# A change to a kernel

A Trainium2 kernel in Tile. Each change is traced through the code before it is run; then its result is given, and at the end why.

## The inputs

From the reference program:

~~~python
D_MODEL = 1024
BATCH = 1
SEQ = 512
DEPTH = 1
DEC_BATCH = 8
DEC_SEQ = 4
PAST_LEN = 4096
PAGE_SIZE = 128
D_MIX = D_MODEL
D_CONV = D_MIX // 2
CONV_W = 3
N_HEADS = 8
HEAD_DIM = (D_MIX - D_CONV) // N_HEADS
N_KV = 2
N_REP = N_HEADS // N_KV
ROT_DIM = HEAD_DIM // 4
ROPE_THETA = 500000.0
N_IDX_HEADS = 8
D_IDX = 64
IDX_ROT = D_IDX // 4
K_TOP = 256
Q_BLOCK = 128
D_FF = 128 * ((8 * D_MODEL // 3 + 127) // 128)
EPS = 1e-6
IN_WIDTHS = (D_CONV, D_CONV, D_CONV, N_HEADS * HEAD_DIM, N_KV * HEAD_DIM, N_KV * HEAD_DIM,
             N_IDX_HEADS * D_IDX, D_IDX, N_IDX_HEADS)
N_IN = sum(IN_WIDTHS)
kernel_name = "hymba_conv_dsa_macaron_step"
_first_inputs = setup_inputs
_narrow_inputs = setup_inputs
~~~

The reference program's inputs, by name, type and shape:

~~~text
x_prompt: float32 [1, 512, 1024]
x_sample: float32 [8, 4, 1024]
cache_k: float32 [1, 320, 128, 2, 64]
cache_v: float32 [1, 320, 128, 2, 64]
cache_idx_k: float32 [1, 320, 128, 64]
cache_conv: float32 [1, 8, 2, 512]
page_table: int32 [8, 32]
ffn1_norm: float32 [1, 1024]
ffn1_w_gate: float32 [1, 1024, 2816]
ffn1_w_up: float32 [1, 1024, 2816]
ffn1_w_down: float32 [1, 2816, 1024]
mix_norm: float32 [1, 1024]
w_in: float32 [1, 1024, 2888]
conv_w: float32 [1, 3, 512]
conv_b: float32 [1, 512]
q_norm: float32 [1, 64]
k_norm: float32 [1, 64]
w_out: float32 [1, 1024, 1024]
ffn2_norm: float32 [1, 1024]
ffn2_w_gate: float32 [1, 1024, 2816]
ffn2_w_up: float32 [1, 1024, 2816]
ffn2_w_down: float32 [1, 2816, 1024]
~~~

## The kernel

This version passes the check below. Parts that the changes do not touch are left out, as marked.

~~~python
import heapq
from contextlib import ExitStack
import numpy as np
import concourse.bass as bass
from concourse import mybir
F32 = mybir.dt.float32
F32R = mybir.dt.float32r
BF16 = mybir.dt.bfloat16
F16 = mybir.dt.float16
I32 = mybir.dt.int32
I16 = mybir.dt.int16
U16 = mybir.dt.uint16
AF = mybir.ActivationFunctionType
ALU = mybir.AluOpType
AX = mybir.AxisListType
PSUM = bass.MemoryType.PSUM
D, DFF, NS, NP = 1024, 2816, 32, 512
T = NS + NP
HT = T // 2
HALVES = ((0, HT), (HT, T))
TILES = ((0, NS + 256), (NS + 256, T))
KC = D // 128
EPS = 1e-6
BLOCKS = [(0, 8), (8, 16), (16, 22)]
BIG = 1e30
FILL = -1.5e38
TAKEN = -3.0e38
K_P, K_S = 128, 256
NSEG, NEXT = 1024, 32
SCW = NSEG + NEXT
KV = 4
F1 = 0.8
F2 = 3.6
DEEP = 2
WARM = (28, 8, 4, 0)
ORDER = '0102132435465767'
FIRST = 5000
SQ = ''
GN = ''
SADD = 1
# ... lines 41 to 47 stand in the diff
START = 13
RATIO = 1.5
ON_ACT = ('qT', 'qiT', 'qbi', 'kiT')
# ... lines 51 to 58 stand in the diff
PLAN2 = {'s': (0, 14.75), 'c': (16, 8.66), 'D': (47, 0.11), 'P': (44, 7.25), 'w': (135, 10.89)}
C_Q, C_K, C_QI, C_KI = 1536, 2048, 2304, 2816
IDX_SCALE = float(np.float32(64 ** -0.5 * 8 ** -0.5))
def host_consts():
    p = np.arange(128)
    c = {}
    half = 8
    inv = np.power(np.float32(500000.0), -np.arange(half, dtype=np.float32) * np.float32(2.0 / 16))
    pos = np.zeros((5, 128), np.float32)
    pos[0] = 4096 + p % 4
    for i in range(4):
        pos[1 + i] = 128 * i + p
    ang = (pos[:, :, None] * inv[None, None, :]).astype(np.float32).astype(np.float64)
    cs = np.concatenate([np.cos(ang), np.cos(ang), -np.sin(ang), np.sin(ang)], axis=-1)
    cs = cs.transpose(1, 0, 2).reshape(128, 5 * 32)
    tri = np.where(p[None, :] <= p[:, None], 0.0, FILL)
    bp, jh, rr, b2, t = p // 32, (p // 16) % 2, (p // 8) % 2, (p // 4) % 2, p % 4
    e = np.arange(NEXT)
    eb, es = e // 4, e % 4
    valid = ((jh == 0) & (rr == 0))[:, None] & (eb[None, :] == (2 * bp + b2)[:, None]) & (es[None, :] <= t[:, None])
    vfill = np.where(valid, 0.0, FILL)
    q2, r2, t2, h2 = p // 64, (p // 32) % 2, (p // 8) % 4, p % 8
    oneh = (np.arange(8)[None, :] == h2[:, None]).astype(np.float64)
    m16 = np.arange(16)
    pat = ((m16 // 8)[None, :] == r2[:, None]) & (((m16 // 4) % 2)[None, :] == q2[:, None]) & ((m16 % 4)[None, :] == t2[:, None])
    need = np.where(p % 32 == 2, 2.0 * K_S - 4.0 * SCW, K_S)
    quarter = 4.0 ** np.arange(8)
    offs = np.stack([quarter, 2 * quarter, 0.5 - 3 * quarter], axis=1).reshape(1, 24)
    search = np.concatenate([need[:, None], np.broadcast_to([1.0, 1.0, -1.0], (128, 3)), np.broadcast_to(offs, (128, 24))], axis=1)
    c["main"] = np.concatenate([np.eye(128), cs, tri, np.tile(np.eye(NS), (4, 1)), valid, vfill, oneh, pat, search, (p % 4)[:, None]], axis=1).astype(np.float32)
    col = np.arange(NSEG)
    spos = (16 * jh + rr)[:, None] + 2 * (col // 128)[None, :] + 32 * (col % 128)[None, :]
    npos = np.concatenate([spos, np.broadcast_to(4096 + es, (128, NEXT))], axis=1)
    selb = np.zeros((128, 4, 128))
    for k in range(4):
        selb[:32, k, :] = (np.arange(32)[:, None] == ((2 * k + q2) * 4 + t2)[None, :])
    c["late"] = selb.reshape(128, 512).astype(np.float32)
    c["pos"] = (8191 - npos).astype(np.int16)
    sel = np.zeros((128, 2, 2, 2, 128))
    b4, tt = p // 32, p % 4
    for s in range(2):
        b = 4 * s + b4
        for a in range(2):
            for r in range(2):
                row = 32 * (b // 2) + 16 * a + 8 * r + 4 * (b % 2) + tt
                sel[row, s, a, r, p] = 1.0
    c["half"] = sel.reshape(128, 1024).astype(np.float16)
    return c
_C = host_consts()
NMAIN = _C["main"].shape[1]
class Trunk:
    def __init__(self, tc, ins, outs):
        self.tc, self.nc, self.i, self.o = tc, tc.nc, ins, outs
        self.pin = False
        self.held = []
        self.streams = {}
        self.slot = 0
        self.busy = self.running = None
        self.done = set()
    def mm(self, *args, **kw):
        ins = self.nc.tensor.matmul(*args, **kw)
        return self.tc.keep_in_program_order(ins) if self.pin else ins
    def tp(self, *args):
        ins = self.nc.tensor.transpose(*args)
        return self.tc.keep_in_program_order(ins) if self.pin else ins
    def wunit(self, name):
        return self.ps.tile([128, 2, 512], F32, name=name, tag="w", bufs=2)
    def sunit(self, name):
        return self.ps.tile([128, 512], F32, name=name, tag="s", bufs=1)
    def funit(self, name):
        return self.ps.tile([128, 512], F32, name=name, tag="f", bufs=2)
    def tunit(self, name):
        return self.ps.tile([128, 512], F32, name=name, tag="t", bufs=1)
    def copy(self, key, out, in_):
        if key in ON_ACT:
            self.nc.scalar.activation(out, in_, AF.Copy)
        else:
            self.nc.vector.tensor_copy(out, in_)
    def stream(self, srcs, n, m, kind="", slot=None):
        nc = self.nc
        if slot is None:
            slot, self.slot = self.slot, (self.slot + 1) % 3
        st = self.sp.tile([128, n * m], F32, name="wst", tag="wst", bufs=WB)
        stv = st.rearrange("p (a b) -> p a b", a=n)
# ... lines 143 to 146 left out
        nc.scalar.activation(hi, st, AF.Copy)
        self.streams[kind] = self.streams.get(kind, 0) + 1
        if kind in ON_POOL and self.streams[kind] % ON_POOL[kind] == 0:
            nc.gpsimd.tensor_tensor(lo, st, hi.bitcast(F32), op=ALU.subtract)
        else:
            nc.vector.tensor_sub(lo, st, hi.bitcast(F32))
# ... lines 153 to 169 left out
    def fmm(self, name, parts, act, n):
        wh, wl = parts
        ah, al = act
        for c0, c1 in HALVES:
            u = self.funit(name)
            for k in range(n):
                for j, (a, b) in enumerate(((wh, ah), (wh, al), (wl, ah))):
                    self.mm(u[:, :HT], a[:, k, :], b[:, k, c0:c1], start=k == 0 and j == 0, stop=k == n - 1 and j == 2)
# ... lines 178 to 227 left out
    def ffn(self, wg, wu, wd, done, late=False):
# ... lines 229 to 244 left out
        with self.tc.tile_pool(name="ffn", bufs=1) as fp:
            for f0, f1 in BLOCKS:
# ... lines 247 to 249 left out
                for f in range(f0, f1):
# ... lines 251 to 259 left out
                    else:
                        G = self.wunit("G")
# ... lines 262 to 264 left out
                    U = self.wunit("U")
# ... lines 266 to 273 left out
                for c in range(KC):
                    parts = self.stream(lambda stv: [(stv, wdv[:, f0:f1, c * 128:(c + 1) * 128])], nf, 128)
                    if end and c == KC - 1:
                        for i, (c0, c1) in enumerate(TILES):
                            Y = self.wunit("Y")
# ... lines 279 to 284 left out
                    else:
                        Y = self.wunit("Y")
# ... lines 287 to 321 left out
    def begin_units(self):
        nc, tc, i = self.nc, self.tc, self.i
        with tc.tile_pool(name="init", bufs=1) as ip, tc.high_priority(offset=FIRST):
# ... lines 325 to 335 left out
            def weights(w, n):
                slot, self.slot = self.slot, (self.slot + 1) % 3
                ts = [self.sp.tile([128, KC, 128], F32, name="wst", tag="wst", bufs=WB)]
# ... lines 339 to 344 left out
            def flip(t):
                _, n = self.ntile(t)
                for h in range(2):
                    flips[t, h] = (self.funit("xT") if t != 1 else self.wunit("xT")[:, 0]).rearrange("p (a b) -> p a b", a=4)
# ... lines 349 to 366 left out
            def parts(hf, c0, c1):
                for c in range(c0, c1):
                    for ins in self.split_act(c, self.par[:, c:c + 1], slice(*TILES[hf])):
                        pin(ins)
# ... lines 371 to 415 left out
            G, U = self.wunit("G"), self.wunit("U")
# ... lines 417 to 458 left out
    def nat(self, i, wparts, m):
# ... lines 460 to 462 left out
        for ws in wparts:
            for k in range(ws[-1].shape[1]):
                if i:
                    wh, wl = ws[0][:, k, :], ws[1][:, k, :]
                    for a, b in ((self.xh, wh), (self.xh, wl), (self.xl, wh)):
                        self.mm(u[:, :m], a[:, n // 3, c0:c0 + rows], b, start=n == 0, stop=n == 3 * KC - 1)
# ... lines 469 to 471 left out
                else:
                    j = 32 * (n % 4)
                    self.mm(u[j:j + 32, :m], self.xs[:, n, :], ws[-1][:, k, :], start=n < 4, stop=n >= KC - 4)
# ... lines 475 to 480 left out
        for c, tag in ((0, "nq"), (256, "nk")):
            w = min(m - c, 256)
            if w > 0:
                t = self.np_.tile([128, 4 if c == 0 else 2, 64], F32, name="part", tag=tag, bufs=NQB if c == 0 else NKB).rearrange("p a b -> p (a b)")
                self.nc.scalar.activation(t[:, :w], u[:, c:c + w], AF.Copy)
                self.mm(v[:NS, c:c + w], self.fold, t[:, :w], start=True, stop=True)
# ... lines 487 to 530 left out
    def idx_group(self, g, i, parts, depth=0):
# ... lines 532 to 539 left out
        if i == 0:
# ... lines 541 to 543 left out
            def turn():
# ... lines 545 to 547 left out
                for rr in range(2):
                    self.copy("qbi", self.qbi[64 * rr:64 * rr + 64, :, rr, :, 4 * g:4 * g + 4],
                                          w[64 * rr:64 * rr + 64, :128].rearrange("p (h b t) -> p b t h", h=4, b=8))
# ... lines 551 to 615 left out
    def key_transpose(self, kn, name):
        w = self.wunit("KTp")
# ... lines 618 to 620 left out
        kt = self.ktp.tile([128, 1024], F32, name=name, tag="KT", bufs=KTB)
        self.nc.scalar.activation(kt, wf, AF.Copy)
        return kt
    def sample_scores(self, mp):
        nc = self.nc
        selb = mp.tile([128, 512], F32, name="selb", tag="flip", bufs=1)
# ... lines 627 to 629 left out
        def head_weights():
            u = self.sunit("wsel")
            for bp in range(4):
                self.mm(u[:, bp * 8:(bp + 1) * 8], selb[:NS, bp * 128:(bp + 1) * 128], self.wi[:NS, 0, :],
# ... lines 634 to 642 left out
        def headsum(out, S, bp, jh):
            self.mm(out, wm[:, bp, jh, :], S, start=True, stop=True)
        sc = self.sc
        kts, SS = {}, {}
        def keys(n, b2):
# ... lines 648 to 650 left out
            kts[n, b2] = self.key_transpose(kn, "kt")
        def scores(n):
            bp = n % 4
            w = self.wunit("ssc")
            for hf in range(2):
                for b2 in range(2):
                    self.mm(w[64 * b2:64 * b2 + 64, hf, :], self.qbi[:, 2 * bp + b2].rearrange("p r t h -> p (r t h)"),
                            kts[n, b2][:, hf * 512:(hf + 1) * 512], start=True, stop=True)
# ... lines 659 to 691 left out
        u = self.wunit("sxp")[:, 0, :]
        for bp in range(4):
            for b2 in range(2):
                self.mm(u[64 * b2:64 * b2 + 64, bp * NEXT:(bp + 1) * NEXT],
                                 self.qbi[:, 2 * bp + b2].rearrange("p r t h -> p (r t h)"), self.kix, start=True, stop=True)
        nc.scalar.activation(sx, u[:, :4 * NEXT].rearrange("p (a b) -> p a b", a=4), AF.Relu)
        u = self.wunit("sxh")[:, 0, :]
# ... lines 699 to 795 left out
    def sample_queries(self):
        for g in range(2):
            self.nc.vector.tensor_copy(self.qbd[64 * g:64 * g + 64, :, g].rearrange("p b c t -> p c b t"),
                                       self.qT[64 * g:64 * g + 64, :, :NS].rearrange("p c (b t) -> p c b t", b=8))
    def prompt_scores(self, pool):
        nc = self.nc
        for j in (2, 1, 3):
# ... lines 803 to 805 left out
            for hp in range(4):
                w = self.wunit("isc")
                for s in range(2):
                    self.mm(w[:, s, :N], self.qiT[64 * s:64 * s + 64, hp, q0:q0 + 128], self.kiT[64 * s:64 * s + 64, :N],
# ... lines 810 to 827 left out
        nc = self.nc
        for j in (2, 1, 3):
            W = self.pw[j]
            self.until(("scores", j), scores)
            for r in range(K_P // 8):
                m8 = pool.tile([128, 8], F32, name="m8", tag="m8", bufs=2)
                nc.vector.max(m8, W)
                nc.vector.match_replace(W, m8, W, TAKEN)
                yield
            nc.vector.tensor_scalar(W, W, -2.0e38, -BIG, op0=ALU.is_gt, op1=ALU.mult)
            self.done.add(("select", j))
            yield
    def conv(self, cs, pool, early=False):
        nc = self.nc
        par = self.par
        w_in = self.i["w_in"][0]
        act = (self.xh, self.xl)
        if cs[0] == 0:
            self.cst = pool.tile([128, 4, 18], F32, name="cst")
            self.ccT = pool.tile([128, 4, 8, 2], F32, name="ccTs")
            self.R2 = self.sm.tile([128, T], F32, name="R2", tag="sq", bufs=1)
            nc.gpsimd.tensor_tensor(self.R2, self.R, self.R, op=ALU.mult)
            cc = pool.tile([128, T], F32, name="cc", tag="gc", bufs=1)[:16, :512]
            nc.scalar.dma_start(cc, self.i["cache_conv"].rearrange("o b j c -> (o b j) c"))
            u = self.tunit("ccT")
            for k in range(4):
                self.tp(u[:, k * 16:(k + 1) * 16], cc[:, k * 128:(k + 1) * 128], self.ident[:16, :16])
            nc.vector.tensor_copy(self.ccT.rearrange("p c b j -> p (c b j)"), u[:, :64])
        st, R2 = self.cst, self.R2
        def product(name, c0, use):
            wh, wl = self.cols(w_in, c0, 128, kind="conv", slot=2 if early and self.groups else None)
            for a, b in HALVES:
                u = self.tunit(name) if early else self.funit(name)
                n = 0
                for k in range(KC):
                    for x, y in ((wh, self.xh), (wh, self.xl), (wl, self.xh)):
                        self.mm(u[:, :HT], x[:, k, :], y[:, k, a:b], start=n == 0, stop=n == 3 * KC - 1)
                        n += 1
                        if early and n in (8, 16):
                            yield
                use(slice(a, b), u[:, :HT])
                if early or a:
                    yield
        for c in cs:
            us = pool.tile([128, 8, 6], F32, name="us", tag="us", bufs=1)
            gc = pool.tile([128, T], F32, name="gc", tag="gc", bufs=1)
            yield from product("gc", 512 + c * 128, lambda hs, w: nc.vector.tensor_mul(gc[:, hs], w, R2[:, hs]))
            nc.gpsimd.tensor_copy(us[:, :, 0:2], self.ccT[:, c])
            ue = gc[:, NS - 2:]
            def gated(hs, w):
                if hs.start == 0:
                    nc.vector.tensor_mul(us[:, :, 2:6], w[:, :NS].rearrange("p (b t) -> p b t", b=8),
                                         gc[:, :NS].rearrange("p (b t) -> p b t", b=8))
                    nc.gpsimd.memset(ue[:, 0:2], 0.0)
                    nc.vector.tensor_mul(gc[:, NS:HT], w[:, NS:], gc[:, NS:HT])
                else:
                    nc.vector.tensor_mul(gc[:, HT:], w, gc[:, HT:])
            yield from product("hc", 1024 + c * 128, gated)
            y = self.y[c]
            yp, ys = y[:, NS:], y[:, :NS].rearrange("p (b t) -> p b t", b=8)
            def wj(j):
                return par[:, 24 + 4 * j + c:25 + 4 * j + c]
            bcol = par[:, 36 + c:37 + c]
            nc.scalar.activation(yp, ue[:, 0:NP], AF.Identity, scale=wj(0), bias=bcol)
            nc.scalar.activation(ys, us[:, :, 0:4], AF.Identity, scale=wj(0), bias=bcol)
            for j in (1, 2):
                nc.vector.scalar_tensor_tensor(yp, ue[:, j:j + NP], wj(j), yp, op0=ALU.mult, op1=ALU.add)
                nc.vector.scalar_tensor_tensor(ys, us[:, :, j:j + 4], wj(j), ys, op0=ALU.mult, op1=ALU.add)
            (nc.gpsimd if YRP else nc.vector).tensor_tensor(y, y, self.R, op=ALU.mult)
            nc.gpsimd.tensor_copy(st[:, c, 0:2], ue[:, NP:NP + 2])
            nc.gpsimd.tensor_copy(st[:, c, 2:18].rearrange("p (b j) -> p b j", b=8), us[:, :, 4:6])
            yield from product("gb", c * 128, lambda hs, w: nc.vector.tensor_mul(y[:, hs], w, y[:, hs]))
        if cs[-1] < 3:
            return
        u = self.funit("cstT")
        for c in range(4):
            self.tp(u[:18, c * 128:(c + 1) * 128], st[:, c, :], self.ident)
        so = pool.tile([128, T], F32, name="cso", tag="gc", bufs=1)[:18, :512]
        nc.scalar.activation(so, u[:18, :], AF.Copy)
        nc.sync.dma_start(self.o["conv_prompt"].rearrange("o b j c -> (o b j) c"), so[0:2, :])
# ... lines 908 to 929 stand in the diff
            self.mm(w[:, rr, :], self.sel[:, st, q // 2, rr, :],
                                  self.bias[:, 512 * (q % 2):512 * (q % 2) + 512], start=alone, stop=True)
    def lgt(self, q, name):
        return self.lgp.tile([128, 1024], F32, name=name, tag=f"L{q}", bufs=1)
    def new_logits(self):
        return [self.lgt(q, f"L{q}") for q in range(4)]
    def raw_logits(self, st):
        self.L = {0: self.new_logits()}
        for q in range(4):
            w = yield from self.qk(st, q, False)
            self.nc.scalar.activation(self.L[0][q], w.rearrange("p a b -> p (a b)"), AF.Copy)
    def logits_end(self, st, L, mx, ap):
        nc = self.nc
        Lx = ap.tile([128, NEXT], F32, name="Lx", tag="Lx", bufs=2)
        u = self.wunit("lgx")[:, 0, :]
        for b4 in range(4):
            self.mm(u[32 * b4:32 * b4 + 32, :NEXT], self.qbd[:, 4 * st + b4].rearrange("p g c t -> p (g c t)"),
                             self.kT[:, :NS], start=True, stop=False)
        self.mm(u[:, :NEXT], self.sel[:, st, 0, 0, :], self.bias[:, NSEG:], start=False, stop=True)
        nc.vector.tensor_scalar(Lx, u[:, :NEXT], 0.125, None, op0=ALU.mult, op1=ALU.max, accum_out=mx[:, 4:5])
        nm = ap.tile([128, 1], F32, name="nm", tag="nm", bufs=2)
        nc.vector.tensor_reduce(nm, mx, axis=AX.X, op=ALU.max, negate=True)
        sums = ap.tile([128, 5], F32, name="sums", tag="sums", bufs=2)
        for q in range(4):
            nc.scalar.activation(L[q], L[q], AF.Exp, bias=nm, accum_out=sums[:, q:q + 1])
        nc.scalar.activation(Lx, Lx, AF.Exp, bias=nm, accum_out=sums[:, 4:5])
        rs = ap.tile([128, 1], F32, name="rs", tag="rs", bufs=2)
        nc.vector.tensor_reduce(rs, sums, axis=AX.X, op=ALU.add)
        nc.vector.reciprocal(rs, rs)
        return Lx, rs
    def pv_new(self, Lx, O, ap):
        nc = self.nc
        u = self.wunit("PxT")
        self.tp(u[:NEXT, 0, :128], Lx, self.ident)
        px = ap.tile([NEXT, 128], F32, name="px", tag="px", bufs=1)
        nc.vector.tensor_copy(px, u[:NEXT, 0, :128])
        for b4 in range(4):
            self.mm(O[32 * b4:32 * b4 + 32, :128], px[:, 32 * b4:32 * b4 + 32], self.vn[:NS, 0, :],
                             start=True, stop=False)
    def pv(self, st, q, L, O, ap):
        nc = self.nc
        vs = [self.gather(self.kvp, self.i["cache_v"], 1024, self.ik[:, q, 4 * st + b4:4 * st + b4 + 1], "cvn", "kv", KV)
              for b4 in range(4)]
        w = self.wunit("PT")
        wf = w.rearrange("p a b -> p (a b)")
        for c in range(8):
            self.tp(wf[:, c * 128:(c + 1) * 128], L[q][:, c * 128:(c + 1) * 128], self.ident)
        pt = ap.tile([128, 8, 128], F32, name="PTs", tag="PTs", bufs=1)
        nc.scalar.activation(pt.rearrange("p a b -> p (a b)"), wf, AF.Copy)
        for c in range(8):
            r = 2 * (c % 4) + c // 4
            for b4 in range(4):
                self.mm(O[32 * b4:32 * b4 + 32, :128], pt[:, c, 32 * b4:32 * b4 + 32],
                                 vs[b4][:, r * 128:(r + 1) * 128], start=False, stop=q == 3 and c == 7)
    def pv_end(self, st, O, rs, ap):
        nc = self.nc
        On = ap.tile([128, 128], F32, name="On", tag="On", bufs=1)
        nc.scalar.activation(On, O[:, :128], AF.Copy, scale=rs)
        u = self.wunit("OT")[:, 0, :]
        self.tp(u[:, :128], On, self.ident)
        for g in range(2):
            gs = slice(64 * g, 64 * g + 64)
            nc.vector.tensor_copy(self.qT[gs, :, 16 * st:16 * st + 16].rearrange("p c (b t) -> p c b t", b=4),
                                  u[gs, :128].rearrange("p (b g c t) -> p g c b t", b=4, g=2, c=4)[:, g])
    def sample_attend(self, ap):
        nc = self.nc
        L0 = self.L[0]
        mx = [ap.tile([128, 5], F32, name="mx", tag="mx", bufs=2) for _ in range(2)]
        for q in range(4):
            w = self.wunit("lgb")
            self.qk_bias(0, q, w, True)
            nc.vector.tensor_tensor_reduce(L0[q], w.rearrange("p a b -> p (a b)"), L0[q], 0.125, -3.0e38,
                                           op0=ALU.add, op1=ALU.max, accum_out=mx[0][:, q:q + 1])
        Lx, rs = self.logits_end(0, L0, mx[0], ap)
        O = self.tunit("O")
        self.pv_new(Lx, O, ap)
        yield
        L1 = []
        for q in range(4):
            self.pv(0, q, L0, O, ap)
# ... lines 1010 to 1026 left out
    def prompt_softmax(self, j, ch, ap):
# ... lines 1028 to 1032 left out
        for s in (0, 2, 1, 3):
# ... lines 1034 to 1036 left out
            self.mm(w[:, :N], self.qT[gs, 2 * ch + c, q0:q0 + 128], self.kT[gs, NS:NS + N], start=True, stop=True)
# ... lines 1038 to 1051 left out
    def prompt_values(self, j, ch, P, ap):
# ... lines 1053 to 1055 left out
        for kt in range(j + 1):
# ... lines 1057 to 1061 left out
            for g in range(2):
                gs = slice(64 * g, 64 * g + 64)
                self.mm(O[gs, :256], self.vn[:, kt + 1, gs], pt[:, 256 * g:256 * g + 256], start=kt == 0, stop=kt == j)
# ... lines 1065 to 1153 left out
    def mixer(self):
        nc, tc, i = self.nc, self.tc, self.i
        self.idx_cols = [([(0, C_QI, 256)], 256), ([(0, C_QI + 256, 328)], 328, KS, (2, 0, 1))]
        with tc.tile_pool(name="mid", bufs=1) as mp:
# ... lines 1158 to 1163 left out
            self.qbd = mp.tile([128, 8, 2, 4, 4], F32, name="qbd")
            nc.gpsimd.memset(self.qbd, 0.0)
            with tc.tile_pool(name="ktp", bufs=1) as self.ktp, tc.tile_pool(name="lgt", bufs=1) as self.lgp, \
                    ExitStack() as left, ExitStack() as r1, ExitStack() as r2:
                sp = r1.enter_context(tc.tile_pool(name="sel", bufs=1, side="right"))
                self.np_ = r2.enter_context(tc.tile_pool(name="nat", bufs=1, side="right"))
                sb_es = ExitStack()
                sb = sb_es.enter_context(tc.tile_pool(name="selb", bufs=1))
# ... lines 1172 to 1239 left out
                def logits():
                    self.until("asked", gens["Q"])
                    yield from self.raw_logits(0)
# ... lines 1243 to 1247 left out
                for n, g in dict(A=index(), B=index_rest(), S=scores(), I=prompt_scores(), V=self.sample_select(sp), Q=queries(),
                                 K=keys(), L=logits(), P=attend(), D=select(), c=conv(), e=early_conv()).items():
# ... lines 1250 to 1270 left out
    def run(self):
        tc, nc = self.tc, self.nc
        with ExitStack() as es:
# ... lines 1274 to 1277 left out
            self.sp = es.enter_context(tc.tile_pool(name="sp", bufs=1))
# ... lines 1279 to 1323 left out
def kernel(**inputs):
# ... lines 1325 to 1328 left out
    arrays, ins, outs = {}, {}, {}
    given = {n: np.ascontiguousarray(inputs[n]) for n in _INS}
    given.update({"c_" + k: v for k, v in _C.items()})
    for n, a in given.items():
        arrays["in_" + n] = a
        ins[n] = nc.dram_tensor("in_" + n, a.shape, mybir.dt.from_np(a.dtype), kind="ExternalInput").ap()
    for n, shape in _OUTS:
        outs[n] = nc.dram_tensor("out_" + n, shape, F32, kind="ExternalOutput").ap()
    with tile.TileContext(nc, schedule_with_timeline_sim=True) as tc:
        Trunk(tc, ins, outs).run()
    r = run_bass_kernel_spmd(nc, [arrays], core_ids=[0])
    return tuple(r.results[0]["out_" + n] for n, _ in _OUTS)
~~~

## The check

Each version is built for the chip and then run in the instruction-level simulator with its race detector on. The run must end, and the outputs must be finite and agree with the reference within bounds. A version can fail by a data race, a semaphore race, a deadlock, NaN or inf, wrong values, a read of memory that it has not written, or a refusal by the build. The simulator fills memory that was never written with NaN and refuses most reads of bytes that still belong to an earlier tile. Tile gives a tile its slot at its first write; tiles of one tag take their slots in the order in which the code first writes them, while other ready work may be reordered; a deadlock over slots is found when the kernel is built. The race detector takes semaphore waits and drains, with what follows from them, as order. Queue order serves between TensorE's matmuls and transposes, except in the row-tile case below; on another engine it does not order a compute instruction's write after an earlier compute instruction's read, whatever the distance. It also counts as data races, when nothing orders them, two engines on one PSUM bank and 32-partition quadrant, reads included; two matmuls from different row tiles of one tiling mode into one bank and quadrant; and two Pool instructions in which different Q7 cores both read or both write the same 16 partitions, the cores being counted from each operand's start partition. A wait on an engine's compute instruction covers its earlier compute instructions. Most reads of SBUF or PSUM bytes last written under another tensor's name are refused, padding included.

## Change 1, to the kernel above

~~~diff
--- before.py
+++ after.py
@@ -41,7 +41,7 @@
 YRP = 0
 NQB = 4
 PWP = ()
-WB = 3
+WB = 2
 NKB = 3
 KS = [3, 3, 2]
 GROUPS = (0, 1, 2, 5, 3)
@@ -51,8 +51,7 @@
 ON_POOL = {'nat': 2, 'conv': 2, 'out0': 2, 'out1': 3}
 ROPE = 'qkij'
 PINNED = 'BQK'
-LGD = 2
-KTB = 3
+KTB = 4
 PSC = 1
 LAG = {'e': 1500, 'A': 5000, 'B': 250, 'S': -1000, 'I': 500, 'Q': -500, 'K': 1500, 'L': 0, 'D': 0, 'V': 500, 'P': 500, 's': -500, 'c': 3000, 'w': 500}
 PLAN = {'e': (20, 2), 'A': (60, 0.26), 'S': (0, 0.51), 'Q': (11, 0.87), 'K': (48, 3.36), 'L': (61, 0.99), 'B': (40, 0.43), 'I': (129, 4.87), 'V': (35, 0.22), 'D': (170, 2.24), 'c': (188, 23.23)}
@@ -908,22 +907,21 @@
         nc.sync.dma_start(self.o["conv_sample"].rearrange("o b j c -> (o b j) c"), so[2:18, :])
     def qk(self, st, q, more):
         nc = self.nc
-        kts, w = [], None
-        def logits(b4):
-            for rr in range(2):
-                self.mm(w[32 * b4:32 * b4 + 32, rr, :], self.qbd[:, 4 * st + b4].rearrange("p g c t -> p (g c t)"),
-                        kts[b4][:, rr], start=True, stop=not more)
+        kts = []
         for b4 in range(4):
             kn = self.gather(self.kvp, self.i["cache_k"], 1024, self.ik[:, q, 4 * st + b4:4 * st + b4 + 1], "ckn", "kv", KV)
             kts.append(self.key_transpose(kn, "KT").rearrange("p (a r b) -> p r a b", r=2, b=128))
             yield
-            if b4 >= LGD:
-                w = w or self.wunit("lg")
-                logits(b4 - LGD)
-        for b4 in range(4 - LGD, 4):
-            yield
-            w = w or self.wunit("lg")
-            logits(b4)
+        yield
+        w = self.wunit("lg")
+        def logits(b4, rr):
+            return self.mm(w[32 * b4:32 * b4 + 32, rr, :], self.qbd[:, 4 * st + b4].rearrange("p g c t -> p (g c t)"),
+                           kts[b4][:, rr], start=True, stop=not more)
+        with self.tc.issue_after(logits(3, 0).ins):
+            for rr in range(2):
+                for b4 in range(4 - (rr == 0)):
+                    logits(b4, rr)
+        yield
         return w
     def qk_bias(self, st, q, w, alone):
         for rr in range(2):
~~~

### Trace

1. The hunks in order.
   - `WB = 3` becomes `WB = 2`: SBUF tag "wst" in pool `sp`, used by `stream` and by `weights` in `begin_units`.
   - `LGD = 2` goes; `KTB = 3` becomes `KTB = 4`: SBUF tag "KT" in pool `ktp`, used by `key_transpose`.
   - `qk`: the loop over `b4` only gathers and transposes. Then come a yield, `w = self.wunit("lg")`, a first matmul `logits(3, 0)`, the other seven inside `issue_after`, a yield, and the return. This touches PSUM tag "w" (two slots of two banks) and tag "KT".

2. Space. A "wst" tile is `[128, KC, 128]` F32 in `weights`, 8*128*4 = 4096 bytes per partition. In `stream` it is `n * m` floats; the printed call `stream(..., nf, 128)` has nf up to 8, again 4096, and KS pieces of 328 columns give 3*328*4 = 3936. A "KT" tile is `[128, 1024]` F32, 4096 bytes. With those sizes the change takes one 4096 from `sp`, which is entered on the run-wide `es`, and adds one 4096 to `ktp`, open only inside `mixer`. While `ktp` is open the sum is unchanged, and elsewhere it falls. No growth appears.

3. How many "KT" tiles does `qk` hold? Trip b4=0 makes KT0 through `kt = self.ktp.tile(...)` written by `scalar.activation(kt, wf, AF.Copy)`. Trip 1 makes KT1, trip 2 KT2, trip 3 KT3. No matmul reads any of them before `logits(3, 0)`, so four are live at once. With three slots KT3 would wait for KT0, whose readers wait behind `logits(3, 0)`, which reads KT3: a cycle. `KTB = 4` gives KT3 the fourth slot, so the cycle does not exist.

4. Does another holder of "KT" take one of the four? `sample_scores` stores `kts[n, b2]` under the same tag. Its readers in `scores(n)` need only `qbi`, the kts pair and a "w" slot. `raw_logits` runs after `self.until("asked", gens["Q"])`, and its gathers index `self.ik`. The score tiles are likely older in tag order, and their release does not need a later KT. For the next q, KT0' waits for the old KT0, whose last readers are `logits(0, 0)` and `logits(0, 1)`; those wait on KT3 and on `w`, both obtainable without KT0'. The count closes.

5. PSUM slots of tag "w". Each `key_transpose` takes a "KTp" unit, released by its copy. The old `qk` held "lg" while the transposes of b4=3 (and the end of b4=2's group) still needed "w". Now `w` is first written by `logits(3, 0)`, after all four KTp units in code order, and is held over a single yield until the caller reads it. Another generator may take a unit at that yield, but `lg` itself needs no further "w" unit before its reader in `raw_logits`. The hold is shorter than before. In `sample_attend` the call for st 1 lies in left-out lines 1010 to 1026; nothing printed there contradicts this.

6. The new emission order. Without a pin, `self.mm(...)` returns the result of `nc.tensor.matmul`, and `.ins` is taken from it. The first write is `w[96:128, 0, :]`. The loop then has `range(4 - (rr == 0))`: rr=0 gives b4 = 0, 1, 2 and rr=1 gives b4 = 0, 1, 2, 3. Together with (3, 0) this is each of the eight pairs exactly once. No block is missing or written twice.

7. Does the start flag of one matmul spoil another? `start=True` with a 32-row output at 32*b4 clears the written bits of one bank and one quadrant, as the Trainium skill's PSUM page has it. Bank rr and quadrant b4 are distinct for all eight, so order does not matter. With `more` true, `qk_bias` adds later with `start=alone` false over all 128 partitions, and its writes overlap each earlier output, so the tracked dependency keeps it behind them.

8. Operands. `qbd[:, 4*st+b4]` is 128 by 32. `kts[b4][:, rr]` is 128 by (4, 128), that is 512 columns, one bank. Both cover partitions 0 to 127, so there is one row tile, and the outputs lie in distinct quadrants: no conflict across row tiles. `qbd` is cleared by `nc.gpsimd.memset(self.qbd, 0.0)` and filled in `sample_queries`; KT is written whole by the copy. No unwritten byte is read.

9. What does `issue_after` add? It puts an issue-order edge from seven matmuls to `logits(3, 0)` on the same engine. Could an edge reverse a dependency? `logits(3, 0)` reads KT3 and `qbd` and writes a fresh `w`; it needs none of the seven. The graph stays acyclic. Data dependencies on KT0 to KT2 are still tracked by Tile, since the edge replaces none. The edge matters only for issue order, so no semaphore is shared or cleared by it.

10. Yields seen by the callers. Old: four in the loop, then two in the tail, six in all. New: four, one, one, again six. A caller that steps the generator counts the same trips, and `w` comes through the return as before. `LGD` has no reader left in the printed code.

11. `WB = 2`: could a third staging tile be needed at once? In `stream` the tile `st` is read by the split into hi and lo immediately after its load, so two slots alternate. `nat` is more delicate: for i == 0 it multiplies by `ws[-1][:, k, :]` alone, which suggests that the unsplit tile is kept until that matmul. With `KS = [3, 3, 2]` three pieces may exist.

12. By hand for that case: p0 in slot 0, p1 in slot 1, p2 waits for p0. The i == 0 loop `for ws in wparts` consumes p0 with k = 0..2 without touching p2, so p0 can be released, then p2 is loaded and the loop goes on. That is no cycle if i == 0 comes before the other values of i in the pinned order (`PINNED = 'BQK'`). If an i > 0 were pinned first, its last matmuls would need p2 while p0 waited behind them. The calls to `nat` lie in left-out lines, so this order is not shown.

13. `weights` in `begin_units` takes one "wst" per call. The printed units there include the pair `G, U`, which fits two slots if one call serves each; the calls are left out. A third load would wait for a split of the first, which is a stall rather than a cycle unless the queue order were pinned the other way.

14. Weighing. The rewritten `qk` is consistent: four KT slots for four live tiles, each logit written once, PSUM order sound. The riskiest new access is `logits(3, 0)`, which waits on KT3 with KT0 to KT2 held; `KTB = 4` closes it. The remaining doubt is the two-slot "wst" tag under pinned matmuls, which would be a deadlock at build. No printed line completes that cycle, so a pass is forecast with moderate confidence.

Verdict before the run: it passes the check (chance of passing: 64 in 100).

### Result

The version passed the check.

## Why change 1 passed

A near version was refused by the build:

~~~text
ValueError: Not enough space for pool "selb" with 14 kb per partition, max_allocated=0 in MemoryType.SB. There was 3 kb per partition left
  Pool allocated at kernel.py:1169
  line 1336, in kernel: Trunk(tc, ins, outs).run()
  line 1271, in run: with ExitStack() as es:
~~~

From that version to this one:

~~~diff
--- before.py
+++ after.py
@@ -42,5 +42,5 @@
 NQB = 4
 PWP = ()
-WB = 3
+WB = 2
 NKB = 3
 KS = [3, 3, 2]
@@ -52,5 +52,5 @@
 ROPE = 'qkij'
 PINNED = 'BQK'
-KTB = 6
+KTB = 4
 PSC = 1
 LAG = {'e': 1500, 'A': 5000, 'B': 250, 'S': -1000, 'I': 500, 'Q': -500, 'K': 1500, 'L': 0, 'D': 0, 'V': 500, 'P': 500, 's': -500, 'c': 3000, 'w': 500}
~~~

Four KT tiles must be live at once, and the space for the fourth had to come from elsewhere. In the new `qk` no logit matmul is emitted before `logits(3, 0)`, which reads `kts[3]`, and `issue_after` queues the other seven behind it. By the code, three slots would make KT3 wait for KT0, whose readers wait behind KT3 (not run). `KTB = 4` prevents that.

The near version had `KTB = 6` with `WB = 3`, and the message reports pool "selb" needing 14 kb with 3 kb left. A KT tile is `[128, 1024]` F32, 4 KiB per partition; a "wst" slot is `[128, KC, 128]` F32, also 4 KiB. Going to `KTB = 4` frees 8 KiB and `WB = 2` frees 4, so about 15 kb stand against 14. The message's figures look rounded. `KTB = 4` alone would give about 11, likely a refusal (not run). The two tags together take 6 slots, 24 KiB, as in the passing kernel (3 and 3), against 9 slots, 36 KiB, in the near version.

The rule that decides the near version is the builder's space check, from the message. The eight matmuls each have their own bank and quadrant, so one `start=True` clears no other's bits; that rule is the skill's PSUM page.

On a chip. No chip run of this version is shown, and a pass in the simulator leaves that open.

The trace in hindsight. Steps 2 and 3 decided it: equal space and four live KT tiles.

Step 5 is partly false: "(and the end of b4=2's group)". In the old loop the transpose for b4=2 and its yield came before `w` was taken, so only the b4=3 transpose followed. Its conclusion stands: three yields of holding became one.

Step 8's "the outputs lie in distinct quadrants" holds only within one bank: the eight outputs share four quadrants over two banks. Its conclusion stands, since all eight use one row tile.

Step 13's "takes one "wst" per call" is unsupported: one tile is printed, but the rest of `weights` is left out. Steps 11 to 13 rest on left-out callers, and so does step 4's order of the score tiles.

The pass settles that two "wst" slots build without deadlock, the second fault suspected there, and that the space suffices. It does not show which unprinted order makes two slots enough.

To carry over. When a reordering delays all readers of a tag until its last tile, count the live tiles against `bufs`, then add the slots gained and given up in bytes across the pools open together.
